# A change to a kernel

A Trainium2 kernel in raw Bass. Each change is traced through the code before it is run; then its result is given, and at the end why.

## The inputs

From the reference program:

~~~python
D_MODEL = 1024
BATCH = 1
SEQ = 128
DEPTH = 2
DEC_BATCH = 1
DEC_SEQ = 512
PAST_LEN = 256
GRID_W = 64
Q_BLOCK = 128
ROPE_THETA = 10000.0
EPS = 1e-6
N_MOD = 6
HEAD_DIM = 64
MIX_W = D_MODEL
MLA_HEADS = 6
MLA_NOPE = 32
MLA_ROPE = 32
MLA_V = 64
KV_RANK = 128
GQA_HEADS = 6
GQA_KV_HEADS = 2
GQA_GROUP = GQA_HEADS // GQA_KV_HEADS
DIFF_HEADS = 4
DIFF_QK = 32
DIFF_V = 64
MLA_W = MLA_HEADS * MLA_V
GQA_W = GQA_HEADS * HEAD_DIM
DIFF_W = DIFF_HEADS * DIFF_V
IN_SIZES = (MLA_HEADS * (MLA_NOPE + MLA_ROPE), KV_RANK, MLA_ROPE,
            GQA_HEADS * HEAD_DIM, GQA_KV_HEADS * HEAD_DIM, GQA_KV_HEADS * HEAD_DIM,
            DIFF_HEADS * 2 * DIFF_QK, DIFF_HEADS * 2 * DIFF_QK, DIFF_HEADS * DIFF_V)
IN_COLS = sum(IN_SIZES)
N_GROUPS = 4
EXPERTS_PER_GROUP = 4
N_EXPERTS = N_GROUPS * EXPERTS_PER_GROUP
TOP_K = 2
D_FF_EXPERT = 256
kernel_name = 'hybrid_diffusion_prefix_trunk_step'
~~~

The reference program's inputs, by name, type and shape:

~~~text
x_prompt: float32 [1, 128, 1024]
x_sample: float32 [1, 512, 1024]
c: float32 [1, 1024]
cache_mla_ckv: float32 [1, 2, 256, 128]
cache_mla_krope: float32 [1, 2, 256, 32]
cache_gqa_k: float32 [1, 2, 256, 2, 64]
cache_gqa_v: float32 [1, 2, 256, 2, 64]
cache_diff_k: float32 [1, 2, 256, 4, 2, 32]
cache_diff_v: float32 [1, 2, 256, 4, 64]
c_ctx: float32 [1024]
norm1_g: float32 [2, 1024]
norm2_g: float32 [2, 1024]
w_mod: float32 [2, 1024, 6144]
b_mod: float32 [2, 6144]
w_in: float32 [2, 1024, 1952]
mla_kv_norm_g: float32 [2, 128]
mla_w_uk: float32 [2, 128, 6, 32]
mla_w_uv: float32 [2, 128, 6, 64]
gqa_q_norm_g: float32 [2, 64]
gqa_k_norm_g: float32 [2, 64]
diff_lambda: float32 [2, 4, 32]
diff_norm_g: float32 [2, 64]
w_out: float32 [2, 1024, 1024]
moe_w_group: float32 [2, 1024, 4]
moe_b_group: float32 [2, 4]
moe_w_router: float32 [2, 1024, 16]
moe_b_router: float32 [2, 16]
moe_w_gate: float32 [2, 16, 1024, 256]
moe_w_up: float32 [2, 16, 1024, 256]
moe_w_down: float32 [2, 16, 256, 1024]
final_norm_g: float32 [1024]
~~~

## The kernel

This version passes the check below. Parts that the changes do not touch are left out, as marked.

~~~python
from contextlib import ExitStack, nullcontext
import numpy as np
import concourse.bass as bass
from concourse import mybir
F32 = mybir.dt.float32
I32 = mybir.dt.int32
ALU = mybir.AluOpType
ACT = mybir.ActivationFunctionType
AX = mybir.AxisListType
P = 128
D = 1024
KC = D // P
DEPTH = 2
T_CTX, T_LAT, PAST = 128, 512, 256
NT = (T_CTX + T_LAT) // P
EPS = 1e-6
GRID_W = 64
ROPE_THETA = 10000.0
RANK = 128
HM, HG, GKV, GJ, HD = 6, 6, 2, 3, 4
FF = 256
# ... lines 22 to 30 stand in the diff
KCOL = [0, 128, 768, 256, 384, 512, 640]
SEEN = [0, 1, 3, 4, 5, 6]
KEYS = NU * P
# ... lines 34 to 48 left out
    return 512 + 128 * (u - 6), 576 + 128 * (u - 6)
WO_COLS = [(0, 384), (384, 768), (768, 1024)]
# ... lines 51 to 66 stand in the diff
SLOT_AT = {u[:3]: u[3] for u in USES}
USE_BEFORE = [max((h for h in range(g) if USES[h][3] == u[3]), default=None) for g, u in enumerate(USES)]
USE_CUM = [16 * sum({"moe": 0, "out": 4}.get(v[0], 1) for v in USES[:g + 1] if v[3] == u[3])
           for g, u in enumerate(USES)]
def trunk(nc, a, o):
# ... lines 72 to 77 left out
    with ctx:
        def sb(name, cols, dt=F32):
            return ctx.enter_context(nc.sbuf_tensor(name, [P, cols], dt))
        def sem(name):
            return ctx.enter_context(nc.semaphore(name))
        x = sb("x", NT * D)
        hT_region = sb("hT_region", KC * NT * P)
        ring = sb("ring", RING * 4096)
        arena = sb("arena", 6 * KEYS + NU * 768 + NT * D)
        qT = sb("qT", 2 * D)
# ... lines 88 to 108 left out
        cond_e = sb("cond_e", KC * 2)
        silu_c = sb("silu_c", KC * 2)
# ... lines 111 to 134 stand in the diff
        slot = [ring[:, s * 4096:(s + 1) * 4096] for s in range(RING)]
        kT = arena[:, 0:6 * KEYS].rearrange("p (j n) -> p j n", j=6)
        V0 = 6 * KEYS
        V = arena[:, V0:V0 + NU * 768].rearrange("p (u n) -> p u n", u=NU)
        Q0 = V0 + NU * 768
# ... lines 140 to 150 stand in the diff
               for s in range(2)]
        y_in = [[v[:, 1024 * k:1024 * (k + 1)] for k in range(2)]
                for v in (hT_region[:, 0:2048], hT_region[:, 2048:4096], arena[:, V0 + 4 * 768:V0 + 4 * 768 + 2048],
# ... lines 154 to 170 left out
        hidT = [work[:, 1024 + 256 * s:1024 + 256 * (s + 1)].rearrange("p (c n) -> p c n", c=2)
# ... lines 172 to 174 left out
        inv9 = small[:, 30:39]
        lam4 = small[:, 86:90]
        lam = small[:, 90:91]
# ... lines 178 to 183 stand in the diff
            if j < MOD_FIRST:
                r = 32 * (j // 2)
# ... lines 186 to 192 left out
        def mod_bank(j):
            return 2 + j % 2 if j < MOD_FIRST else 1 + 2 * (j % 2)
# ... lines 195 to 202 stand in the diff
        s_cond = sem("s_cond")
        s_modbias = sem("s_modbias")
# ... lines 205 to 214 left out
        s_hg = [[sem(f"s_hg{l}_{s}") for s in range(2)] for l in range(DEPTH)]
        s_yout = [[sem(f"s_yout{l}_{s}") for s in range(2)] for l in range(DEPTH)]
        s_yin = [sem(f"s_yin{t}") for t in range(NT)]
        s_fill = sem("s_fill")
# ... lines 219 to 224 left out
        mod_evac = sem("mod_evac")
# ... lines 226 to 241 left out
        qt_done = sem("qt_done")
# ... lines 243 to 261 left out
        wo_done = sem("wo_done")
# ... lines 263 to 277 left out
        r_rows = sem("r_rows")
        idx_ready = sem("idx_ready")
        experts_ready = sem("experts_ready")
        gt_done = [sem(f"gt_done{l}") for l in range(DEPTH)]
        gt_evac_d = [sem(f"gt_evac_d{l}") for l in range(DEPTH)]
        gt_evac_a = [sem(f"gt_evac_a{l}") for l in range(DEPTH)]
        gu_done = [sem(f"gu_done{l}") for l in range(DEPTH)]
        sig_done = [sem(f"sig_done{l}") for l in range(DEPTH)]
        hid_ready = [sem(f"hid_ready{l}") for l in range(DEPTH)]
        ht_done = [sem(f"ht_done{l}") for l in range(DEPTH)]
        ht_evac = [sem(f"ht_evac{l}") for l in range(DEPTH)]
        dn_done = [sem(f"dn_done{l}") for l in range(DEPTH)]
# ... lines 290 to 304 left out
        def key_norm_rows(pool, l, t, rsqrt):
            pool.wait_ge(ss9_ready, l * NT + t + 1)
            rsqrt(rs9, ss9, 9).then_inc(rs9_ready, 1)
            if t == 0:
# ... lines 309 to 311 left out
                for dst, src in (
# ... lines 313 to 318 left out
                    pool.dma_start(dst, src).then_inc(s_ctxout, 16)
        def y_copy_a(act, l, i):
            with if_used(act, i):
                act.wait_ge(dn_done[l], i + 1)
                y_buffer_free(act, l, i)
                act.activation(y_out[i % 2][:, 512:1024], ps[:, 6, :], ACT.Copy).then_inc(y_evac_a[l], 1)
        def y_buffer_free(eng, l, i):
            if i >= 2:
                eng.wait_ge(s_yout[l][i % 2], 16 * (i // 2))
# ... lines 328 to 336 stand in the diff
            RT[0] += n
            return v
        def v3(v, n):
            return v.rearrange("p (t n) -> p t n", n=n)
        def v4(v):
            return v.rearrange("p (t g e) -> p t g e", t=NT, g=NGRP)
        r_gm, r_gs, r_gex, r_gtop = rt(5), rt(20), rt(20), rt(5)
        r_t1, r_t2, r_t3, r_og = rt(20), rt(20), rt(5), rt(20)
# ... lines 345 to 354 stand in the diff
        @block.sync
        def _(sp):
            for k, src in enumerate((a["c_ctx"], a["c"][0])):
                sp.dma_start(cond[:, k * KC:(k + 1) * KC], src.rearrange("(p c) -> p c", c=KC)).then_inc(s_cond, 16)
            def slot_free(g):
                uk, ul, ui, _ = USES[USE_BEFORE[g]]
                if uk == "mod":
                    sp.wait_ge(mod_done, ul * N_MOD + ui + 1)
                elif uk == "in":
                    sp.wait_ge(z_done, ul * 4 * NT + 4 * (NT - 1) + ui + 1)
                    if ui == 3:
# ... lines 366 to 408 stand in the diff
                if kind == "in" and i < 2 and l >= 1:
                    sp.wait_ge(s_yin[i], l * 32)
                if USE_BEFORE[g] is not None:
                    slot_free(g)
                if kind == "out":
                    c0, c1 = WO_COLS[i]
                    wo, dst = a["w_out"][l], to[:, 0:KC * (c1 - c0)].rearrange("p (c n) -> p c n", c=KC)
                    for rows, p0, c_ in ((wo[0:384], 0, 0), (wo[384:576], 0, 3), (wo[576:768], 64, 3),
# ... lines 417 to 419 left out
                        sp.dma_start(dst[p0:p0 + np_, c_:c_ + nc_, :],
                                     rows.rearrange("(c p) n -> p c n", p=np_)[:, :, c0:c1]
                                     ).then_inc(w_landed[at], 16)
                    continue
                name, (c0, c1) = {"mod": ("w_mod", (i * 512, (i + 1) * 512)), "in": ("w_in", BLK[min(i, 3)])}[kind]
                sp.dma_start(to[:, 0:KC * (c1 - c0)].rearrange("p (c n) -> p c n", c=KC),
                             a[name][l].rearrange("(p c) n -> p c n", c=KC)[:, :, c0:c1]
                             ).then_inc(w_landed[at], 16)
        @block.gpsimd
        def _(pool):
            dma = pool.dma_start
            for v in (ident[:], wuk[:], sel64[:], k_tok[:]):
# ... lines 432 to 461 stand in the diff
            pool.memset(sel64[64:128, 1:2], 1.0 / 64)
            pool.drain()
            pool.sem_inc(c_const, 1)
            dma(x_t[0], a["x_prompt"][0]).then_inc(s_x0, 16)
            roots = [0]
            def rsqrt(out, v, n):
                pool.tensor_scalar(v, v, EPS, None, ALU.add).then_inc(eps_in, 1)
# ... lines 469 to 518 left out
            pool.wait_ge(w_landed[0], 32)
# ... lines 520 to 525 stand in the diff
                for k in range(2):
                    dma(mod_rows[l, k], a["b_mod"][l]).then_inc(s_modbias, 16)
            for l in range(DEPTH):
# ... lines 529 to 557 left out
                def rows(dst, j):
                    for k in range(2):
                        dma(dst[:, k, :], row_b(mod_rows[l, k, j * D:(j + 1) * D], D)
                            ).then_inc(s_bcast, 16)
                for t in range(NT - 1):
                    squares(t)
# ... lines 564 to 571 stand in the diff
                dma(gate1l, row_b(mod_rows[l, 1, 2 * D:3 * D], D)).then_inc(s_gate1, 16)
                rows(b2b, 3)
# ... lines 574 to 576 left out
                dma(gate2c, row_b(mod_rows[l, 0, 5 * D:6 * D], D)).then_inc(s_gate2, 16)
                for t in range(NT):
# ... lines 579 to 581 left out
                    dma(h_rows[t * P:(t + 1) * P, :], h2).then_inc(s_hout, 16)
                pool.wait_ge(slots_ready, l + 1)
# ... lines 584 to 595 stand in the diff
                        if i < 2:
                            pool.wait_ge(wo_done, l * 15 + 15)
# ... lines 598 to 602 left out
                        ).then_inc(s_hg[l][i % 2], 16)
                    if i >= 3:
                        y_store(i - 3)
                    if i == 1:
                        if l + 1 < DEPTH:
                            pool.wait_ge(modT_done, 2 * l + 4)
                        dma(gate2l, row_b(mod_rows[l, 1, 5 * D:6 * D], D)).then_inc(s_gate2, 16)
                        if l + 1 == DEPTH:
                            dma(gain_f, row_b(a["final_norm_g"], D)).then_inc(s_final, 16)
                    if 3 <= i < 9 and l + 1 < DEPTH:
# ... lines 613 to 621 stand in the diff
                            out=y_in[t][k], out_offset=None, in_=y_rows,
                            in_offset=bass.IndirectOffsetOnAxis(ap=slots_i[:, k * NT + t:k * NT + t + 1], axis=0)
# ... lines 624 to 628 left out
            def y_leaves(t):
                pool.wait_ge(f_out, t + 1)
                dst = o["y_prompt"][0] if t == 0 else o["y_sample"][0, (t - 1) * P:t * P, :]
# ... lines 632 to 641 left out
        def _(act):
# ... lines 643 to 651 left out
            def norm1_sums(l, t):
# ... lines 653 to 660 left out
                act.activation(xn[t % 2], x_t[t], ACT.Square, scale=D ** -0.5,
                               accum_out=ss1[:, t:t + 1]).then_inc(ss1_ready, 1)
# ... lines 663 to 682 left out
            def final_sums(t):
                act.wait_ge(x_ready, (DEPTH - 1) * NT + t + 1)
                act.activation(work[:, 1024 * (t % 2):1024 * (t % 2 + 1)], x_t[t], ACT.Square, scale=D ** -0.5,
                               accum_out=ssf[:, t:t + 1]).then_inc(f_ss, 1)
                act.drain()
            for l in range(DEPTH):
# ... lines 689 to 735 left out
                def probs(k, m):
# ... lines 737 to 741 left out
                    act.activation(v, v, ACT.Exp, bias=negm[:, 2 * (k % 3) + m:2 * (k % 3) + m + 1], scale=-1.0,
                                   accum_out=sums[:, c:c + 1]).then_inc(exp_done, 1)
# ... lines 744 to 803 left out
                def rows_in(i):
                    with if_used(act, i):
                        act.wait_ge(gt_done[l], i + 1)
                        if i >= 2:
                            act.wait_ge(gu_done[l], i - 1)
                        act.activation(hgT[i % 2][:, 4:8, :], ps[:, 1, :].rearrange("p (c n) -> p c n", c=4),
                                       ACT.Copy).then_inc(gt_evac_a[l], 1)
# ... lines 811 to 844 left out
        def _(dve):
# ... lines 846 to 870 left out
            for l in range(DEPTH):
# ... lines 872 to 1019 left out
                def difference(k):
# ... lines 1021 to 1029 left out
                    to = p1
                    if p in (6, 8):
                        to = dbuf if t else dctx
# ... lines 1033 to 1078 left out
                def x_add(t, b):
                    c0, c1 = WO_COLS[b]
# ... lines 1081 to 1087 stand in the diff
                    tt(x_t[t][:, c0:c1], x_t[t][:, c0:c1], xo_tmp[:, 0:c1 - c0], ALU.add).then_inc(xo_done, 1)
                    dve.drain()
# ... lines 1090 to 1153 left out
                tt(r_d, r_m2, r_m1, ALU.subtract).then_inc(r_sub, 1)
                first_of(v3(r_es2, 4), r_m2, r_o2)
                for O_, o_ in ((r_O1, r_o1), (r_O2, r_o2)):
                    tt(v4(O_), v3(r_og, 4).unsqueeze(3).to_broadcast([P, NT, NGRP, EPG]),
# ... lines 1158 to 1168 stand in the diff
                dve.drain()
# ... lines 1170 to 1199 stand in the diff
                red(r_sl[:, 0:NT], v3(r_O1, NE), AX.X, ALU.add)
                red(r_sl[:, NT:2 * NT], v3(r_O2, NE), AX.X, ALU.add)
# ... lines 1202 to 1208 stand in the diff
                tt(tile_hot, by_tile(r_tl), tiles, ALU.is_ge)
                dve.drain()
                red(r_tl, tile_hot, AX.X, ALU.add)
# ... lines 1212 to 1217 left out
                tt(place_hot, r_sl.unsqueeze(2).to_broadcast([P, 2 * NT, P]),
                   lane[:].unsqueeze(1).to_broadcast([P, 2 * NT, P]), ALU.is_equal)
                tok = tok_id[:].unsqueeze(2).to_broadcast([P, NT, N_ET])
# ... lines 1221 to 1226 stand in the diff
                dve.drain()
                tt(r_den, r_den, r_gtop, ALU.mult)
                dve.drain()
# ... lines 1230 to 1237 stand in the diff
                        if i >= 2:
                            dve.wait_ge(gu_done[l], i - 1)
                        cp(hgT[i % 2][:, 0:4, :], ps[:, 0, :].rearrange("p (c n) -> p c n", c=4)).then_inc(gt_evac_d[l], 1)
# ... lines 1241 to 1253 left out
                def hiddenT(i):
                    with if_used(dve, i):
                        dve.wait_ge(ht_done[l], i + 1)
                        if i >= 2:
                            dve.wait_ge(dn_done[l], i - 1)
                        cp(hidT[i % 2], ps[:, 4, 0:FF].rearrange("p (c n) -> p c n", c=2)).then_inc(ht_evac[l], 1)
                def y_copy(i):
                    with if_used(dve, i):
                        dve.wait_ge(dn_done[l], i + 1)
                        y_buffer_free(dve, l, i)
                        cp(y_out[i % 2][:, 0:512], ps[:, 5, :]).then_inc(y_evac_d[l], 1)
                load_tiles_used(dve, l)
                rows_in(0)
# ... lines 1267 to 1276 stand in the diff
                    add_experts(l, t)
# ... lines 1278 to 1282 left out
        def _(pe):
            mm = pe.matmul
# ... lines 1285 to 1303 left out
            def mod_T(l):
# ... lines 1305 to 1307 left out
                for j in range(2):
                    if j == 1:
                        pe.wait_ge(modT_done, 2 * l + 1)
                    for c in range(KC):
                        at = 2 * (KC * j + c)
# ... lines 1313 to 1342 left out
            for l in range(DEPTH):
                w_slots = {}
                def landed(kind, i):
# ... lines 1346 to 1583 left out
                def rows_T(i):
                    with if_used(pe, i):
                        pe.wait_ge(s_hg[l][i % 2], 16 * (i // 2 + 1))
                        if i >= 1:
                            pe.wait_ge(gt_evac_d[l], i)
                            pe.wait_ge(gt_evac_a[l], i)
                        else:
                            pe.wait_ge(xo_done, l * 15 + 15)
                        for c in range(KC):
# ... lines 1593 to 1611 stand in the diff
                        if i >= 1:
                            pe.wait_ge(ht_evac[l], i)
                        for c in range(2):
                            last = tr(ps[:, 4, c * P:(c + 1) * P], hid[i % 2][:, c:FF:2])
# ... lines 1616 to 1639 stand in the diff
                        down(i - 1)
# ... lines 1641 to 1649 left out
def _rope_table():
# ... lines 1651 to 1654 left out
    row, col = (n // GRID_W).astype(np.float32), (n % GRID_W).astype(np.float32)
# ... lines 1656 to 1668 left out
def kernel(**inputs):
# ... lines 1670 to 1672 left out
    arrays, a, o = {}, {}, {}
# ... lines 1674 to 1679 stand in the diff
    for name, shape in _OUTS:
        o[name] = nc.dram_tensor(f"out_{name}", shape, F32, kind="ExternalOutput").ap()
# ... lines 1682 to 1684 left out
~~~

## The check

Each version is built for the chip and then run in the instruction-level simulator with its race detector on. The run must end, and the outputs must be finite and agree with the reference within bounds. A version can fail by a data race, a semaphore race, a deadlock, NaN or inf, wrong values, a read of memory that it has not written, or a refusal by the build. The simulator fills memory that was never written with NaN and refuses most reads of bytes that still belong to an earlier tile.

## Change 1, to the kernel above

~~~diff
--- before.py
+++ after.py
@@ -22,9 +22,13 @@
 NE, NGRP, EPG = 16, 4, 4
 BLK = [(0, 512), (512, 928), (928, 1440), (1440, 1952)]
 N_PAIR = 2 * NT * P
-N_ET = (N_PAIR + NE * (P - 1)) // P
+HALF = P // 2
+N_ET = ((N_PAIR + NE * HALF) // HALF - 1 + 1) // 2
+N_HALF = 2 * N_ET
+C_MAX = NT * P // HALF
 N_SLOT = N_ET * P
 MIN_ET = -(-N_PAIR // P)
+EI_SLOT, EI_NEW, EI_A, EI_FORM, EI_USED = N_HALF, 2 * N_HALF, 3 * N_HALF, 3 * N_HALF + N_ET, 4 * N_HALF
 N_SMALL_IN = 20
 N_SMALL_FIRST = 12
 NU = 2 + NT
@@ -51,16 +55,30 @@
 RING = 4
 N_MOD = 12
 MOD_FIRST = 4
+LATE = (3, 2, 0, 1)
+EVEN_SLOTS = (LATE[0], LATE[2])
+def step_tables():
+    at = [LATE[x % RING] for x in range(NE)] + [0]
+    a, form = [], []
+    for x in range(NE):
+        odd, even = (x, x + 1) if x % 2 else (x + 1, x)
+        a += [at[x], at[odd]]
+        form += [2, EVEN_SLOTS.index(LATE[even % RING])]
+    out = np.zeros((2, 2, NE), np.float32)
+    for k, g in enumerate((a, form)):
+        for x in range(NE - 1):
+            out[k, 1, x] = g[2 * x + 1] - g[2 * x]
+            out[k, 0, x] = g[2 * x + 2] - g[2 * x + 1]
+    return out
 def ring_uses():
-    late = (3, 2, 0, 1)
     uses = [("mod", 0, j, j) for j in range(MOD_FIRST)]
     for l in range(DEPTH):
         uses += [("in", l, b, b) for b in range(len(BLK))]
         uses += [("mod", l, j, (j - MOD_FIRST) % 3) for j in range(MOD_FIRST, N_MOD)]
         uses += [("out", l, b, (b + N_MOD - MOD_FIRST) % 3) for b in range(len(WO_COLS))]
         if l + 1 < DEPTH:
-            uses += [("mod", l + 1, j, late[j]) for j in range(MOD_FIRST)]
-        uses += [("moe", l, i, late[i % RING]) for i in range(N_ET)]
+            uses += [("mod", l + 1, j, LATE[j]) for j in range(MOD_FIRST)]
+        uses += [("moe", l, e, LATE[e]) for e in range(RING)]
     return uses
 USES = ring_uses()
 USE_AT = {u[:3]: g for g, u in enumerate(USES)}
@@ -111,24 +129,20 @@
         modrow = sb("modrow", 2 * 512)
         modcol = sb("modcol", 2 * 2 * KC)
         small = sb("small", 160)
-        negh = sb("negh", 16)
         sums = sb("sums", 2 * MAPS)
-        fac = sb("fac", 16)
         rec1 = sb("rec1", 4)
         msv = sb("msv", 4)
         negm = sb("negm", 6)
         coef = sb("coef", 2)
         desc = sb("desc", 4)
-        k128 = sb("k128", NT)
-        le = sb("le", NE * NE)
         lt = sb("lt", NT * NT)
-        iota_t = sb("iota_t", N_ET)
         rout_w = sb("rout_w", 2 * NT)
         tok_id = sb("tok_id", NT)
         lane = sb("lane", P)
+        lane_w = sb("lane_w", 64)
         slots_i = sb("slots_i", 2 * NT, I32)
         idx = sb("idx", N_ET, I32)
-        experts_i = sb("experts_i", N_ET + 1, I32)
+        experts_i = sb("experts_i", EI_USED + 1, I32)
         ps = ctx.enter_context(nc.psum_tensor("ps", [P, 8, 512], F32))
         x_t = [x[:, t * D:(t + 1) * D] for t in range(NT)]
         hT = hT_region[:].rearrange("p (c n) -> p c n", c=KC)
@@ -140,11 +154,11 @@
         q_tok = [arena[:, Q0 + t * D:Q0 + (t + 1) * D] for t in range(NT)]
         gate1c, gate1l = arena[:, 1024:2048], arena[:, 0:1024]
         b2b = arena[:, 2048:4096].rearrange("p (k n) -> p k n", k=2)
-        gate2c = arena[:, 4096:5120]
+        gate2c = qT[:, 0:D]
         gain_f = arena[:, 0:1024]
-        gain_b = q_tok[1]
+        gain_b = q_tok[4]
         a2b = arena[:, Q0 + 2 * D:Q0 + 4 * D].rearrange("p (k n) -> p k n", k=2)
-        w_dn = [arena[:, 9216 + 2048 * s:9216 + 2048 * (s + 1)] for s in range(2)]
+        DN0 = 4096
         y_out = [arena[:, 13312 + 1024 * s:13312 + 1024 * (s + 1)] for s in range(2)]
         hg = [hT_region[:, 1024 * s:1024 * (s + 1)] for s in range(2)]
         hgT = [hT_region[:, 2048 + 1024 * s:2048 + 1024 * (s + 1)].rearrange("p (c n) -> p c n", c=KC)
@@ -178,6 +192,12 @@
         neglam = small[:, 91:92]
         ss2, rs2 = small[:, 104:109], small[:, 109:114]
         ssf, rsf = small[:, 114:119], small[:, 119:124]
+        fac, negh = small[:, 39:55], small[:, 55:71]
+        slot_step = small[:, 124:140]
+        by_step = lane_w[:, 0:64].rearrange("p (k n) -> p k n", k=2)
+        k64 = small[:, 140:150]
+        iota_t = lane[:, 0:N_HALF]
+        two = lane[:, 0:N_HALF:2]
         k_view = [k_tok[:, 640 * s:640 * (s + 1)] for s in range(2)]
         gate2l = modrow[:, 0:D]
         def mod_rows_of(j):
@@ -195,8 +215,10 @@
         mod_c = modcol[:].rearrange("p (j k c) -> p j k c", j=2, k=2)
         silu_v = silu_c[:].rearrange("p (k c) -> p k c", k=2)
         w_landed = [sem(f"w_landed{s}") for s in range(RING)]
+        wgu_first = [sem(f"wgu_first{e}") for e in range(RING)]
+        wd_first = [sem(f"wd_first{e}") for e in range(RING)]
         wgu_landed = [[sem(f"wgu_landed{l}_{s}") for s in range(RING)] for l in range(DEPTH)]
-        wd_landed = [[sem(f"wd_landed{l}_{s}") for s in range(2)] for l in range(DEPTH)]
+        wd_landed = [[sem(f"wd_landed{l}_{s}") for s in range(RING)] for l in range(DEPTH)]
         s_setup_dma = sem("s_setup_dma")
         s_small = sem("s_small")
         s_vcache = sem("s_vcache")
@@ -328,9 +350,13 @@
         tiles_used = {}
         def load_tiles_used(eng, l):
             eng.wait_ge(experts_ready, l + 1)
-            tiles_used[eng] = eng.value_load(experts_i[0:1, N_ET:N_ET + 1], min_val=MIN_ET, max_val=N_ET)
+            tiles_used[eng] = eng.value_load(experts_i[0:1, EI_USED:EI_USED + 1], min_val=MIN_ET, max_val=N_ET)
         def if_used(eng, i):
             return eng.If(tiles_used[eng] > i) if i >= MIN_ET else nullcontext()
+        def else_inc(eng, i, signal, by):
+            if i >= MIN_ET:
+                with eng.Else():
+                    eng.sem_inc(signal, by)
         RT = [0]
         def rt(n, base=work):
             v = base[:, RT[0]:RT[0] + n]
@@ -345,10 +371,13 @@
         r_sel, r_es, r_m1, r_m2, r_o1, r_o2 = rt(80), rt(20), rt(5), rt(5), rt(20), rt(20)
         r_es2, r_d, r_ex2, r_den = rt(20), rt(5), rt(5), rt(5)
         r_O1, r_O2, r_M = rt(80), rt(80), rt(80)
-        r_cn, r_rank, r_big, r_add = rt(80), rt(80), rt(400), rt(80)
+        r_cn, r_rank, r_big, r_add = rt(80), rt(80), rt(N_HALF * NE), rt(80)
         r_c, r_nt, r_incl, r_excl = rt(16), rt(16), rt(16), rt(16)
-        r_sl, r_tl, r_ex = rt(2 * NT), rt(2 * NT), rt(N_ET)
+        r_sl, r_tl, r_ex = rt(2 * NT), rt(2 * NT), rt(N_HALF)
+        r_at, r_one, r_two, r_used = rt(N_HALF), rt(N_HALF), rt(N_ET), rt(1)
+        r_par, r_lim, r_steps, r_le = rt(NE // 2), rt(NE), rt(2 * N_ET), rt(NE * NE)
         assert RT[0] <= 2048
+        r_wide = hT_region[:, 4352:4352 + N_HALF * NE]
         tile_hot = hT_region[:, 2048:2048 + 2 * NT * N_ET].rearrange("p (k i) -> p k i", i=N_ET)
         pair_tok = hT_region[:, 2560:2560 + 2 * NT * N_ET].rearrange("p (k i) -> p k i", i=N_ET)
         place_hot = hT_region[:, 3072:3072 + 2 * NT * P].rearrange("p (k n) -> p k n", n=P)
@@ -366,43 +395,53 @@
                         sp.wait_ge(pv_done, (ul + 1) * NUT)
                 elif uk == "out":
                     sp.wait_ge(wo_done, ul * 15 + 3 * (NT - 1) + ui + 1)
-                elif USES[g][0] == "moe":
-                    sp.wait_ge(gu_done[ul], ui + 1)
                 else:
-                    for tile in range(ui % RING, ui + 1, RING):
-                        if tile >= MIN_ET - RING:
-                            with if_used(sp, tile):
-                                sp.wait_ge(gu_done[ul], tile + 1)
-            def tile_expert(l, i):
-                return sp.snap(l * NE + sp.value_load(experts_i[0:1, i:i + 1], min_val=0, max_val=NE - 1))
-            def down_weights(l, i):
-                with if_used(sp, i):
-                    if i >= 2:
-                        sp.wait_ge(dn_done[l], i - 1)
-                    else:
-                        sp.wait_ge(wo_done, l * 15 + 15)
-                    sp.dma_start(w_dn[i % 2].rearrange("p (c n) -> p c n", c=2),
-                                 a["moe_w_down"].rearrange("l e (p c) n -> (l e) p c n", c=2)[tile_expert(l, i)]
-                                 ).then_inc(wd_landed[l][i % 2], 16)
+                    sp.wait_ge(gu_done[ul], N_ET)
+            def gate_up_weights(l, e, to, landed):
+                dst = to.rearrange("p (c k n) -> p c k n", c=KC, k=2)
+                for k, name in enumerate(("moe_w_gate", "moe_w_up")):
+                    sp.dma_start(dst[:, :, k, :], a[name].rearrange("l e (p c) f -> (l e) p c f", c=KC)[e]
+                                 ).then_inc(landed, 16)
+            def down_weights(l, e, to, landed):
+                sp.dma_start(to.rearrange("p (c n) -> p c n", c=2),
+                             a["moe_w_down"].rearrange("l e (p c) n -> (l e) p c n", c=2)[e]).then_inc(landed, 16)
+            def first_of_expert(u):
+                return sp.If(sp.value_load(experts_i[0:1, EI_NEW + u:EI_NEW + u + 1], min_val=0, max_val=1) > 0)
+            def expert_and_slot(l, u):
+                e = sp.value_load(experts_i[0:1, u:u + 1], min_val=0, max_val=NE - 1)
+                at = sp.value_load(experts_i[0:1, EI_SLOT + u:EI_SLOT + u + 1], min_val=0, max_val=RING - 1)
+                return sp.snap(l * NE + e), at
+            def gate_up_of_step(l, i):
+                sp.wait_ge(gu_done[l], i - 1)
+                for u in (2 * i, 2 * i + 1):
+                    with first_of_expert(u):
+                        e, at = expert_and_slot(l, u)
+                        gate_up_weights(l, e, ring[:, bass.ds(sp.snap(at * 4096), 4096)], wgu_landed[l][u % RING])
+                    with sp.Else():
+                        sp.sem_inc(wgu_landed[l][u % RING], 32)
+            def down_of_step(l, i):
+                sp.wait_ge(dn_done[l], i - 1)
+                for u in (2 * i, 2 * i + 1):
+                    with first_of_expert(u):
+                        e, at = expert_and_slot(l, u)
+                        down_weights(l, e, arena[:, bass.ds(sp.snap(at * 2048 + DN0), 2048)], wd_landed[l][u % RING])
+                    with sp.Else():
+                        sp.sem_inc(wd_landed[l][u % RING], 16)
             for g, (kind, l, i, at) in enumerate(USES):
-                if kind == "moe" and i == 0:
-                    load_tiles_used(sp, l)
-                if kind == "moe" and i == 1:
-                    sp.wait_ge(s_hg[l][0], 16)
                 to = slot[at]
                 if kind == "moe":
-                    with if_used(sp, i):
-                        slot_free(g)
-                        dst = to.rearrange("p (c k n) -> p c k n", c=KC, k=2)
-                        e = tile_expert(l, i)
-                        for k, name in enumerate(("moe_w_gate", "moe_w_up")):
-                            sp.dma_start(dst[:, :, k, :],
-                                         a[name].rearrange("l e (p c) f -> (l e) p c f", c=KC)[e]
-                                         ).then_inc(wgu_landed[l][i % RING], 16)
-                    if i >= 1:
-                        down_weights(l, i - 1)
-                    if i == N_ET - 1:
-                        down_weights(l, i)
+                    slot_free(g)
+                    gate_up_weights(l, l * NE + i, to, wgu_first[i])
+                    if i == 0:
+                        sp.wait_ge(wo_done, l * 15 + 15)
+                    down_weights(l, l * NE + i, arena[:, DN0 + 2048 * at:DN0 + 2048 * (at + 1)], wd_first[i])
+                    if i == RING - 1:
+                        sp.wait_ge(experts_ready, l + 1)
+                        for step in range(2, N_ET + 1):
+                            if step < N_ET:
+                                gate_up_of_step(l, step)
+                            if step > 2:
+                                down_of_step(l, step - 1)
                     continue
                 if kind == "in" and i == 0 and l == 0:
                     sp.wait_ge(w_landed[2], 16)
@@ -432,30 +471,29 @@
                 pool.memset(v, 0.0)
             pool.memset(tri[:], 1.0)
             pool.memset(ones[:], 1.0)
-            pool.memset(le[:], 1.0)
             pool.memset(lt[:], 1.0)
-            pool.memset(negh[:], -0.5)
+            pool.memset(negh, -0.5)
             pool.memset(inv9[:, 0:1], 1.0 / RANK)
             pool.memset(inv9[:, 1:9], 1.0 / 64)
             pool.iota(desc[:], pattern=[[-1, 4]], base=4, channel_multiplier=0,
                       allow_small_or_imprecise_dtypes=True)
-            pool.iota(k128[:], pattern=[[P, NT]], base=0, channel_multiplier=0,
+            pool.iota(k64, pattern=[[HALF, C_MAX]], base=0, channel_multiplier=0,
                       allow_small_or_imprecise_dtypes=True)
-            pool.iota(iota_t[:], pattern=[[1, N_ET]], base=0, channel_multiplier=0,
-                      allow_small_or_imprecise_dtypes=True)
+            for e in range(RING):
+                pool.memset(slot_step[:, e:NE:RING], float(LATE[(e + 1) % RING] - LATE[e]))
             pool.iota(tok_id[:], pattern=[[P, NT]], base=0, channel_multiplier=1,
                       allow_small_or_imprecise_dtypes=True)
             pool.iota(lane[:], pattern=[[1, P]], base=0, channel_multiplier=0,
                       allow_small_or_imprecise_dtypes=True)
             pool.drain()
+            pool.memset(k64[:, 0:1], -1.0)
+            pool.memset(slot_step[:, NE - 1:NE], 0.0)
             pool.affine_select(out=ident[:], in_=ident[:], compare_op=ALU.not_equal, fill=1.0, base=0,
                                pattern=[[-1, P]], channel_multiplier=1)
             pool.affine_select(out=tri[:], in_=tri[:], compare_op=ALU.is_gt, fill=0.0, base=0,
                                pattern=[[1, P]], channel_multiplier=-1)
             pool.affine_select(out=lt[:], in_=lt[:], compare_op=ALU.is_gt, fill=0.0, base=0,
                                pattern=[[1, NT], [-1, NT]], channel_multiplier=0)
-            pool.affine_select(out=le[:], in_=le[:], compare_op=ALU.is_ge, fill=0.0, base=0,
-                               pattern=[[1, NE], [-1, NE]], channel_multiplier=0)
             pool.drain()
             pool.memset(sel64[0:64, 0:1], 1.0 / 64)
             pool.drain()
@@ -520,6 +558,8 @@
             dma(x[:, D:].rearrange("p (t n) -> p t n", t=NT - 1),
                 a["x_sample"][0].rearrange("(t p) n -> p t n", p=P)).then_inc(s_setup_dma, 16)
             norm1_root(0, 1)
+            dma(by_step[0:1, :, :].rearrange("p k n -> p (k n)"),
+                a["step_tables"].rearrange("k m e -> (k m e)").unsqueeze(0)).then_inc(s_fill, 16)
             small_loads(0, N_SMALL_FIRST, N_SMALL_IN)
             value_loads(0)
             for l in range(DEPTH):
@@ -564,8 +604,10 @@
                     factors(t)
                     if t == 2:
                         pool.wait_ge(qt_done, l * 2 * NT + 8)
+                        rows(a2b, 4)
+                    if t == 3:
+                        pool.wait_ge(qt_done, l * 2 * NT + 10)
                         dma(gain_b, row_b(a["norm2_g"][l], D)).then_inc(s_bcast, 16)
-                        rows(a2b, 4)
                 pool.wait_ge(s_done, (l + 1) * NS)
                 pool.wait_ge(s_ctxout, l * 96 + 96)
                 dma(gate1c, row_b(mod_rows[l, 0, 2 * D:3 * D], D)).then_inc(s_gate1, 16)
@@ -584,12 +626,13 @@
                 pool.wait_ge(idx_ready, l + 1)
                 pool.wait_ge(s_hout, l * 80 + 80)
                 if l == 0:
-                    pool.wait_ge(s_fill, 16)
+                    pool.wait_ge(s_fill, 32)
                 def y_store(i):
                     with if_used(pool, i):
                         pool.wait_ge(y_evac_d[l], i + 1)
                         pool.wait_ge(y_evac_a[l], i + 1)
                         dma(y_rows[i * P:(i + 1) * P, :], y_out[i % 2]).then_inc(s_yout[l][i % 2], 16)
+                    else_inc(pool, i, s_yout[l][i % 2], 16)
                 load_tiles_used(pool, l)
                 for i in range(N_ET):
                     with if_used(pool, i):
@@ -613,9 +656,8 @@
                         small_loads(l + 1, N_SMALL_IN * (i - 3) // 6, N_SMALL_IN * (i - 2) // 6)
                 for i in range(N_ET - 3, N_ET):
                     y_store(i)
-                for i in range(MIN_ET - 2, N_ET):
-                    with if_used(pool, i):
-                        pool.wait_ge(s_yout[l][i % 2], 16 * (i // 2 + 1))
+                for k in range(2):
+                    pool.wait_ge(s_yout[l][k], 16 * (N_ET // 2))
                 for t in range(NT):
                     for k in range(2):
                         pool.indirect_dma_start(
@@ -1081,7 +1123,7 @@
                     n = 3 * t + b
                     if n == 0:
                         dve.wait_ge(s_gate1, (l + 1) * 32)
-                        dve.wait_ge(s_fill, 16)
+                        dve.wait_ge(s_fill, 32)
                     dve.wait_ge(wo_done, l * 15 + n + 1)
                     tt(xo_tmp[:, 0:c1 - c0], ps[:, n % 4, 0:c1 - c0], (gate1l if t else gate1c)[:, c0:c1], ALU.mult)
                     dve.drain()
@@ -1158,11 +1200,13 @@
                        v3(o_, 4).unsqueeze(2).to_broadcast([P, NT, NGRP, EPG]), ALU.mult)
                 dve.drain()
                 tt(r_M, r_O1, r_O2, ALU.add).then_inc(r_mask, 1)
+                tt(r_le.rearrange("p (e s) -> p e s", e=NE), lane[:, 0:NE].unsqueeze(2).to_broadcast([P, NE, NE]),
+                   lane[:, 0:NE].unsqueeze(1).to_broadcast([P, NE, NE]), ALU.is_ge)
                 dve.wait_ge(r_count, l + 1)
                 cp(r_cn, ps[:, 6, 128:208])
                 cp(r_rank, ps[:, 6, 256:336])
                 dve.drain()
-                big4 = r_big.rearrange("p (t e s) -> p t e s", t=NT, e=NE)
+                big4 = r_big[:, 0:NT * NE * NT].rearrange("p (t e s) -> p t e s", t=NT, e=NE)
                 tt(big4, r_cn.rearrange("p (s e) -> p e s", e=NE).unsqueeze(1).to_broadcast([P, NT, NE, NT]),
                    v3(lt[:], NT).unsqueeze(2).to_broadcast([P, NT, NE, NT]), ALU.mult)
                 red(r_c, r_cn.rearrange("p (s e) -> p e s", e=NE), AX.X, ALU.add)
@@ -1170,30 +1214,43 @@
                 red(v3(r_add, NE), big4, AX.X, ALU.add)
                 dve.drain()
                 tt(r_rank, r_rank, r_add, ALU.add)
-                b3 = r_big[:, 0:NE * NT].rearrange("p (e s) -> p e s", e=NE)
-                tt(b3, r_c.unsqueeze(2).to_broadcast([P, NE, NT]),
-                   k128[:].unsqueeze(1).to_broadcast([P, NE, NT]), ALU.is_gt)
+                b3 = r_big[:, 0:NE * C_MAX].rearrange("p (e s) -> p e s", e=NE)
+                tt(b3, r_c.unsqueeze(2).to_broadcast([P, NE, C_MAX]),
+                   k64.unsqueeze(1).to_broadcast([P, NE, C_MAX]), ALU.is_gt)
                 dve.drain()
                 red(r_nt, b3, AX.X, ALU.add)
                 dve.drain()
                 b5 = r_big[:, 0:NE * NE].rearrange("p (e s) -> p e s", e=NE)
                 tt(b5, r_nt.unsqueeze(1).to_broadcast([P, NE, NE]),
-                   le[:].rearrange("p (e s) -> p e s", e=NE), ALU.mult)
+                   r_le.rearrange("p (e s) -> p e s", e=NE), ALU.mult)
                 dve.drain()
                 red(r_incl, b5, AX.X, ALU.add)
                 dve.drain()
-                b6 = r_big[0:1, 0:N_ET * NE].rearrange("p (i e) -> p i e", e=NE)
-                tt(b6, r_incl[0:1, :].unsqueeze(1).to_broadcast([1, N_ET, NE]),
-                   iota_t[0:1, :].unsqueeze(2).to_broadcast([1, N_ET, NE]), ALU.is_le)
                 tt(r_excl, r_incl, r_nt, ALU.subtract)
-                dve.drain()
-                red(r_ex[0:1, :], b6, AX.X, ALU.add)
-                stt(v3(r_rank, NE), r_excl.unsqueeze(1).to_broadcast([P, NT, NE]), float(P), v3(r_rank, NE),
-                    ALU.mult, ALU.add)
-                dve.drain()
-                cp(experts_i[0:1, N_ET:N_ET + 1], r_incl[0:1, NE - 1:NE])
-                dve.drain()
-                ts(experts_i[0:1, 0:N_ET], r_ex[0:1, :], float(NE - 1), None, ALU.min).then_inc(experts_ready, 1)
+                ts(r_par, r_incl[:, 0:NE:2], 0.5, None, ALU.mult)
+                dve.drain()
+                halves = lane[:, 0:N_ET + 1]
+                b7 = r_big[:, 0:NE // 2 * (N_ET + 1)].rearrange("p (e s) -> p e s", s=N_ET + 1)
+                tt(b7, r_par.unsqueeze(2).to_broadcast([P, NE // 2, N_ET + 1]),
+                   halves.unsqueeze(1).to_broadcast([P, NE // 2, N_ET + 1]), ALU.is_equal)
+                ts(r_lim[:, 0:NE:2], r_nt[:, 0:NE:2], float(HALF), -float(HALF), ALU.mult, ALU.add)
+                ts(r_lim[:, 1:NE:2], r_nt[:, 1:NE:2], 0.0, float(HALF), ALU.mult, ALU.add)
+                dve.drain()
+                red(r_par, b7, AX.X, ALU.add)
+                tt(v3(r_add, NE), v3(r_rank, NE), r_lim.unsqueeze(1).to_broadcast([P, NT, NE]), ALU.is_ge)
+                dve.drain()
+                ts(r_par, r_par, -float(HALF), float(HALF), ALU.mult, ALU.add)
+                dve.drain()
+                par2 = r_par.unsqueeze(1).unsqueeze(3).to_broadcast([P, NT, NE // 2, 2])
+                a4 = r_add.rearrange("p (t e k) -> p t e k", t=NT, k=2)
+                tt(a4, a4, par2, ALU.mult)
+                ts(r_excl, r_excl, float(HALF), None, ALU.mult)
+                dve.drain()
+                tt(r_excl[:, 1:NE:2], r_excl[:, 1:NE:2], r_par, ALU.subtract)
+                tt(r_rank, r_rank, r_add, ALU.add)
+                dve.drain()
+                tt(v3(r_rank, NE), v3(r_rank, NE), r_excl.unsqueeze(1).to_broadcast([P, NT, NE]), ALU.add)
+                dve.drain()
                 tt(r_O1, r_O1, r_rank, ALU.mult)
                 tt(r_O2, r_O2, r_rank, ALU.mult)
                 dve.drain()
@@ -1202,7 +1259,7 @@
                 dve.drain()
                 def by_tile(v):
                     return v.unsqueeze(2).to_broadcast([P, 2 * NT, N_ET])
-                tiles = iota_t[:].unsqueeze(1).to_broadcast([P, 2 * NT, N_ET])
+                tiles = iota_t[:, 0:N_ET].unsqueeze(1).to_broadcast([P, 2 * NT, N_ET])
                 cp(slots_i[:], r_sl).then_inc(slots_ready, 1)
                 ts(r_tl, r_sl, 1.0 / P, None, ALU.mult)
                 dve.drain()
@@ -1221,6 +1278,37 @@
                 for k in range(2):
                     last = tt(pair_tok[:, k * NT:(k + 1) * NT, :], tile_hot[:, k * NT:(k + 1) * NT, :], tok, ALU.mult)
                 last.then_inc(r_hot, 1)
+                b6 = r_big[0:1, :].rearrange("p (i e) -> p i e", e=NE)
+                row = slice(0, 1)
+                tt(b6, r_incl[row, :].unsqueeze(1).to_broadcast([1, N_HALF, NE]),
+                   iota_t[row, :].unsqueeze(2).to_broadcast([1, N_HALF, NE]), ALU.is_le)
+                ts(r_two[row, :], two[row, :], r_incl[row, NE - 1:NE], None, ALU.is_lt, ALU.add,
+                   accum_out=r_used[row, :])
+                dve.drain()
+                red(r_ex[row, :], b6, AX.X, ALU.add)
+                ts(experts_i[row, EI_USED:EI_USED + 1], r_used[row, :], 0.0, None, ALU.add)
+                b8 = r_big[row, :].rearrange("p (i n) -> p i n", n=2 * NE)
+                b9 = r_wide[row, :].rearrange("p (i n) -> p i n", n=2 * NE)
+                for k in range(2):
+                    dve.drain()
+                    tt(b9, b8, by_step[row, k, :].unsqueeze(1).to_broadcast([1, N_ET, 2 * NE]), ALU.mult)
+                    dve.drain()
+                    red(r_steps[row, k * N_ET:(k + 1) * N_ET], b9, AX.X, ALU.add)
+                dve.drain()
+                tt(b6, b6, slot_step[row, :].unsqueeze(1).to_broadcast([1, N_HALF, NE]), ALU.mult)
+                ts(r_ex[row, :], r_ex[row, :], float(NE - 1), None, ALU.min)
+                dve.drain()
+                red(r_at[row, :], b6, AX.X, ALU.add)
+                tt(r_one[row, 1:N_HALF], r_ex[row, 1:N_HALF], r_ex[row, 0:N_HALF - 1], ALU.subtract)
+                dve.drain()
+                ts(experts_i[row, EI_SLOT:EI_SLOT + N_HALF], r_at[row, :], float(LATE[0]), None, ALU.add)
+                cp(experts_i[row, 0:N_HALF], r_ex[row, :])
+                ts(experts_i[row, EI_A:EI_A + N_ET], r_steps[row, 0:N_ET], float(LATE[0]), None, ALU.add)
+                ts(experts_i[row, EI_FORM:EI_FORM + N_ET], r_steps[row, N_ET:2 * N_ET], 2.0, None, ALU.add)
+                stt(experts_i[row, EI_NEW + 1:EI_NEW + N_HALF], r_ex[row, 1:N_HALF], float(RING), r_one[row, 1:N_HALF],
+                    ALU.is_ge, ALU.mult).then_inc(experts_ready, 1)
+                dve.wait_ge(r_rows, l + 1)
+                cp(idx[:], ps[:, 6, 352:352 + N_ET]).then_inc(idx_ready, 1)
                 dve.wait_ge(r_exp, 2 * l + 2)
                 red(r_gtop, v3(r_gex, 4), AX.X, ALU.add)
                 ts(r_den, r_ex2, 1.0, None, ALU.add)
@@ -1230,8 +1318,6 @@
                 dve.reciprocal(rout_w[:, 0:NT], r_den)
                 dve.drain()
                 tt(rout_w[:, NT:2 * NT], rout_w[:, 0:NT], r_ex2, ALU.mult)
-                dve.wait_ge(r_rows, l + 1)
-                cp(idx[:], ps[:, 6, 352:352 + N_ET]).then_inc(idx_ready, 1)
                 def rows_in(i):
                     with if_used(dve, i):
                         dve.wait_ge(gt_done[l], i + 1)
@@ -1267,10 +1353,10 @@
                 for i in range(N_ET + 1):
                     if i >= 1:
                         hiddenT(i - 1)
+                    if i + 1 < N_ET:
+                        rows_in(i + 1)
                     if i < N_ET:
                         hidden(i)
-                    if i + 1 < N_ET:
-                        rows_in(i + 1)
                     if i >= 1:
                         y_copy(i - 1)
                 for t in range(2 if l + 1 < DEPTH else NT):
@@ -1593,19 +1679,34 @@
                             last = tr(ps[:, c // 4, (c % 4) * P:(c % 4 + 1) * P], hg[i % 2][:, c:D:KC])
                         last.then_inc(gt_done[l], 1)
                 def gate_up(i):
+                    form[i] = pe.value_load(experts_i[0:1, EI_FORM + i:EI_FORM + i + 1], min_val=0, max_val=2)
+                    a_at[i] = pe.value_load(experts_i[0:1, EI_A + i:EI_A + i + 1], min_val=0, max_val=RING - 1)
                     with if_used(pe, i):
-                        pe.wait_ge(wgu_landed[l][i % RING], 32 * (i // RING + 1))
-                        w = slot[SLOT_AT["moe", l, i]].rearrange("p (c n) -> p c n", c=KC)
-                        pe.wait_ge(gt_evac_d[l], i + 1)
-                        pe.wait_ge(gt_evac_a[l], i + 1)
-                        if i >= 2:
-                            pe.wait_ge(hid_ready[l], i - 1)
-                        elif l + 1 < DEPTH:
-                            pe.wait_ge(mod_evac, (l + 1) * N_MOD + MOD_FIRST)
-                        for c in range(KC):
-                            last = mm(ps[:, 2 + i % 2, :], hgT[i % 2][:, c, :], w[:, c, :],
-                                      start=(c == 0), stop=(c == KC - 1))
-                        last.then_inc(gu_done[l], 1)
+                        for u in (2 * i, 2 * i + 1):
+                            if u < RING:
+                                pe.wait_ge(wgu_first[u], 32 * (l + 1))
+                            else:
+                                pe.wait_ge(wgu_landed[l][u % RING], 32 * (u // RING))
+                        wa = ring[:, bass.ds(pe.snap(a_at[i] * 4096), 4096)].rearrange("p (c n) -> p c n", c=KC)
+                        g = ps[:, 2 + i % 2, :]
+                        h = hgT[i % 2]
+                        def of_two(b):
+                            wb = slot[b].rearrange("p (c n) -> p c n", c=KC)
+                            for c in range(KC):
+                                mm(g[0:HALF, :], h[:, c, 0:HALF], wa[:, c, :], start=(c == 0), stop=(c == KC - 1))
+                                last = mm(g[HALF:P, :], h[:, c, HALF:P], wb[:, c, :],
+                                          start=(c == 0), stop=(c == KC - 1))
+                            last.then_inc(gu_done[l], 1)
+                        with pe.If(form[i] > 1):
+                            for c in range(KC):
+                                last = mm(g, h[:, c, :], wa[:, c, :], start=(c == 0), stop=(c == KC - 1))
+                            last.then_inc(gu_done[l], 1)
+                        with pe.Else():
+                            with pe.If(form[i] > 0):
+                                of_two(EVEN_SLOTS[1])
+                            with pe.Else():
+                                of_two(EVEN_SLOTS[0])
+                    else_inc(pe, i, gu_done[l], 1)
                 def hidden_T(i):
                     with if_used(pe, i):
                         pe.wait_ge(hid_ready[l], i + 1)
@@ -1616,24 +1717,47 @@
                         last.then_inc(ht_done[l], 1)
                 def down(i):
                     with if_used(pe, i):
-                        pe.wait_ge(wd_landed[l][i % 2], 16 * (i // 2 + 1))
+                        for u in (2 * i, 2 * i + 1):
+                            if u < RING:
+                                pe.wait_ge(wd_first[u], 16 * (l + 1))
+                            else:
+                                pe.wait_ge(wd_landed[l][u % RING], 16 * (u // RING))
                         pe.wait_ge(ht_evac[l], i + 1)
                         if i >= 1:
                             pe.wait_ge(y_evac_d[l], i)
                             pe.wait_ge(y_evac_a[l], i)
-                        w = w_dn[i % 2].rearrange("p (c n) -> p c n", c=2)
-                        for k in range(2):
-                            for c in range(2):
-                                last = mm(ps[:, 5 + k, :], hidT[i % 2][:, c, :], w[:, c, k * 512:(k + 1) * 512],
-                                          start=(c == 0), stop=(c == 1))
-                        last.then_inc(dn_done[l], 1)
+                        wa = arena[:, bass.ds(pe.snap(a_at[i] * 2048 + DN0), 2048)].rearrange("p (c n) -> p c n", c=2)
+                        h = hidT[i % 2]
+                        def of_two(b):
+                            wb = arena[:, DN0 + 2048 * b:DN0 + 2048 * (b + 1)].rearrange("p (c n) -> p c n", c=2)
+                            for k in range(2):
+                                y = ps[:, 5 + k, :]
+                                for c in range(2):
+                                    cols = slice(k * 512, (k + 1) * 512)
+                                    mm(y[0:HALF, :], h[:, c, 0:HALF], wa[:, c, cols], start=(c == 0), stop=(c == 1))
+                                    last = mm(y[HALF:P, :], h[:, c, HALF:P], wb[:, c, cols],
+                                              start=(c == 0), stop=(c == 1))
+                            last.then_inc(dn_done[l], 1)
+                        with pe.If(form[i] > 1):
+                            for k in range(2):
+                                for c in range(2):
+                                    last = mm(ps[:, 5 + k, :], h[:, c, :], wa[:, c, k * 512:(k + 1) * 512],
+                                              start=(c == 0), stop=(c == 1))
+                            last.then_inc(dn_done[l], 1)
+                        with pe.Else():
+                            with pe.If(form[i] > 0):
+                                of_two(EVEN_SLOTS[1])
+                            with pe.Else():
+                                of_two(EVEN_SLOTS[0])
+                    else_inc(pe, i, dn_done[l], 1)
                 load_tiles_used(pe, l)
+                form, a_at = {}, {}
                 rows_T(0)
                 for i in range(N_ET + 1):
+                    if i < N_ET:
+                        gate_up(i)
                     if i >= 1:
                         hidden_T(i - 1)
-                    if i < N_ET:
-                        gate_up(i)
                     if i + 1 < N_ET:
                         rows_T(i + 1)
                     if i >= 1:
@@ -1674,6 +1798,7 @@
     given = {name: np.ascontiguousarray(inputs[name]) for name in _INS}
     given["rope_table"] = _rope_table()
     given["layer_consts"] = _layer_consts()
+    given["step_tables"] = step_tables()
     for name, v in given.items():
         arrays[f"in_{name}"] = v
         a[name] = nc.dram_tensor(f"in_{name}", v.shape, mybir.dt.from_np(v.dtype), kind="ExternalInput").ap()
~~~

### Trace

1. Hunks in the diff's order.
 - Constants: `N_ET`, `N_HALF`, and offsets into `experts_i`.
 - `LATE`, `step_tables` and `ring_uses`: four "moe" uses per layer.
 - Buffers: `negh` and `fac` move into `small`; `le`, `k128` and `iota_t` go; `lane_w` is new; `gate2c` moves to `qT`, `gain_b` to `q_tok[4]`, and the down weights to arena 4096 on.
 - Semaphores: `wgu_first`, `wd_first`, and four `wd_landed` per layer.
 - `else_inc`; router scratch `rt`.
 - SP: preload of experts 0..3, then loads per step.
 - Pool: constants, `by_step` load, `gain_b` wait, `s_yout` totals.
 - DVE: half-tile routing, `experts_i` fields, `rows_in` ahead of `hidden`.
 - PE: `gate_up` and `down` with two forms, `gate_up` ahead of `hidden_T`.

2. Sizes. `N_PAIR` is 1280 and `HALF` is 64. `N_ET` is (2304 // 64 - 1 + 1) // 2 = 18 and `N_HALF` is 36. The field starts are 36, 72, 108, 126 and 144, so `experts_i` has 145 columns and the fields do not overlap. The scratch runs 50, 115, 265, 300, 540, 1356, 1420, 1476, 1567, 1883, which is under the asserted 2048. The largest `r_big` view is 36 * 16 = 576, its exact size. `r_wide` ends at 4352 + 576 = 4928 of 5120. These close.

3. Arena. `V0` is 5376 and `Q0` is 10752. The four down slots cover 4096 to 12288, and `y_out` covers 13312 to 15360. Does `gain_b`, now 14848 to 15872, hit `y_out[1]` at 14336 to 15360? It serves norm 2, before the routing, while `y_out` is written after the expert matmuls; `a2b` (12800 to 14848) has the same lifetime. The early down loads wait for `wo_done` at `l * 15 + 15`, when attention has finished with V and the queries. No fault is found here.

4. Slot reuse on SP. Could the load for expert e overwrite expert e-4 while it is in use? `k64[:, 0:1]` is -1, so every expert has at least one half. If e first appears at half u, e-4 ends at u-4 or earlier, thus at step i-2 or earlier. `gate_up_of_step` has `sp.wait_ge(gu_done[l], i - 1)`, which is step i-2 finished. For i = 2, experts 0..3 are already preloaded. The line closes it. It also keeps u and u+4 from sharing `wgu_landed` in flight: u = 8 is issued at step 4, after `gu_done` 3, and step 2 had waited for u = 4.

5. Store totals. Even and odd steps number 9 each, so `16 * (N_ET // 2)` = 144 is met by stores and `else_inc` together. A skipped step U+1 increments the parity of U-1 only after `y_store(U-1)` waited for `y_evac_d` and `y_evac_a`, hence after the last buffer wait on that parity. This closes.

6. PSUM in the half form. `g[0:HALF, :]` and `g[HALF:P, :]` share bank 2 + i % 2, both with `start=(c == 0)`, interleaved. Could one start clear the other's sums? The Trainium skill's page "PSUM — Partial Sum Buffer" says the clear covers the bank on the 32-partition quadrants written, and that groups in different quadrants are independent. Partitions 0..63 and 64..127 are different quadrants, so this closes.

7. `gate_up` on PE, line by line. The removed lines are `pe.wait_ge(gt_evac_d[l], i + 1)`, `pe.wait_ge(gt_evac_a[l], i + 1)`, the `hid_ready` wait and the `mod_evac` wait, besides the weight wait. The new body waits only for `wgu_first[u]` or `wgu_landed[l][u % RING]`, then reads `h = hgT[i % 2]`.

 Bank reuse first: does gate_up(2) overwrite bank 2 before hidden(0) has read it? In the previous trip hidden_T(0) waited for `hid_ready` 1 on the same queue. That one closes.

8. Who orders the reads of `hgT`? DVE writes `hgT[i % 2][:, 0:4, :]` and then increments `gt_evac_d`; ACT writes chunks 4 to 7 and increments `gt_evac_a`. Both start only after `gt_done` i + 1, from the transposes of rows_T(i).

 For i = 0, PE issues rows_T(0), then gate_up(0): two value loads, waits `wgu_first[0]` and `wgu_first[1]` at 32 * (l + 1), then the matmuls on `hgT[0]`. The preload that raises `wgu_first` depends on `slot_free`, an earlier use of the ring, and not on the row copies. Nothing else in gate_up(0) waits for DVE or ACT.

9. Could a neighbouring wait cover later trips? In trip 4 the queue holds gate_up(4), hidden_T(3), rows_T(5), down(3). The transposes for tile 4 came in trip 3, where rows_T(4) waited for `gt_evac_d` 4, that is, the copies of tiles 0..3. The counts of copy 5, which fills `hgT[0]` for tile 4, are first waited for by rows_T(5), behind gate_up(4). down(2), between rows_T(4) and gate_up(4), waits for `ht_evac` 3 and `y_evac` 2. On DVE, hiddenT(2) comes before rows_in(4), so `ht_evac` does not imply the copy. On the last used trip the waits ahead of gate_up are the same.

 So the matmuls read `hgT` unordered with both writers. The architecture page of the Trainium skill says the engines run in parallel and are ordered only by semaphores. The columns hold earlier data (`tile_hot` and `place_hot` occupy 2048 onward), so the bytes have been written, but by other work.

10. `mod_evac`. In layer 0, gate_up(0) and gate_up(1) write banks 2 and 3, which `mod_bank` gives to j = 0..3 of the next layer. The dropped wait was the one that named those evacuations in `gate_up`; other covering waits may lie in lines left out. Secondary.

11. `dn_done` in skipped steps. With U steps used, down(U) does `pe.sem_inc` in its Else. Between down(U-1) and it no PE wait remains, so `y_copy(U-1)`, waiting for `dn_done` U, could be met by that increment. The PSUM page warns that a sequencer increment may fire before earlier matmuls complete. For `gu_done`, down(U-2) waits for `ht_evac` U-1, whose transposes follow gate_up(U-1), so that one is ordered. The `dn_done` case is a possible semaphore race, met late in the layer and only when U is below 18.

12. DVE order. Trip i has hiddenT(i-1), rows_in(i+1), hidden(i); PE issues gate_up(i), hidden_T(i-1), rows_T(i+1). Each wait looks back along that order, so no cycle appears in the printed lines.

13. Weighing. The unguarded read of `hgT` is met in layer 0 at the first expert step, on every schedule and independent of the routing. The `dn_done` ambiguity comes later and depends on the routing. Wrong values would follow, but the detector should report the unordered SBUF accesses first. The forecast is a data race on `hgT` between PE and the DVE and ACT copies.

Verdict before the run: it fails with a data race (chance of passing: 4 in 100).

### Result

The version failed with a data race.

~~~text
RaceCondition: Single-core race (core 0)
WRITE(hT_region) without proper synchronization with prior op READ(hT_region) which is PE instruction #2152, but this WRITE is only synchronized with PE instructions through #2151.
Prior Instruction I-15439 :  PE Matmult out=[dt.float32@ps_set+1024:[[4096, 128], [1, 512]]] in=[dt.float32@ring_set:R[PE_tmp_15437][[16384, 128], [1, 512]], dt.float32@hT_region_set+2048:[[5120, 128], [1, 128]]] start_tensor_calc=True stop_tensor_calc=False tile_size=(128, 128) tile_position=(0, 0) 
Current Instruction I-10500 : DVE TensorCopy wait:S[gt_done0]>=1 out=[dt.float32@hT_region_set+2048:[[5120, 128], [1, 512]]] in=[dt.float32@ps_set:[[4096, 128], [1, 512]]]  update:S[gt_evac_d0]++1
~~~

## Trying a fix

Steps 7 to 9 found it: PE matmul #2152 is the first of gate_up(0), and the copy behind `gt_done0` >= 1 fills `hgT[0]` at column 2048, ordered only through transpose #2151. Steps 10 and 11 name `mod_evac` and the `dn_done` Else, mended too.

~~~diff
--- before.py
+++ after.py
@@ -1688,4 +1688,8 @@
                             else:
                                 pe.wait_ge(wgu_landed[l][u % RING], 32 * (u // RING))
+                        pe.wait_ge(gt_evac_d[l], i + 1)
+                        pe.wait_ge(gt_evac_a[l], i + 1)
+                        if i < 2 and l + 1 < DEPTH:
+                            pe.wait_ge(mod_evac, (l + 1) * N_MOD + MOD_FIRST)
                         wa = ring[:, bass.ds(pe.snap(a_at[i] * 4096), 4096)].rearrange("p (c n) -> p c n", c=KC)
                         g = ps[:, 2 + i % 2, :]
@@ -1750,5 +1754,8 @@
                             with pe.Else():
                                 of_two(EVEN_SLOTS[0])
-                    else_inc(pe, i, dn_done[l], 1)
+                    if i >= MIN_ET:
+                        with pe.Else():
+                            pe.wait_ge(dn_done[l], i)
+                            pe.sem_inc(dn_done[l], 1)
                 load_tiles_used(pe, l)
                 form, a_at = {}, {}
~~~

Both copies of tile i are now waited for before its matmuls read `hgT`. They depend on rows_T(i), queued one trip earlier, so the new order of PE and DVE closes no cycle in the printed lines. The `mod_evac` wait stands where it stood before, and `dn_done` always reaches i before a skipped down(i). The main risk is a second fault in the new routing fields, the nested forms or the moved buffers that the first race hid. Chance of passing: 72 in 100.

The patched version stopped with an error in the simulator.

~~~text
RuntimeError: Attempt to update semaphore #149 s_yout0_1 but it's being used by a software dma
~~~

### A second try, on top of the first

The run passed the place of the first race, so that race is gone, and a fault that it hid now shows. Semaphore #149, `s_yout0_1`, counts the stores of odd steps in layer 0. `y_store` issues them from Pool, so they are software DMAs, each adding 16. The change added `else_inc(pool, i, s_yout[l][i % 2], 16)`, by which the Pool sequencer updates the same semaphore in a skipped step, and the simulator refuses that. Step 5 checked the sum of 144 and the order of a skipped step's increment, not this. This repair leaves `s_yout` to the DMAs alone. The total of `16 * (N_ET // 2)` then cannot be met when steps are skipped, so the earlier waits, one per used step from `MIN_ET - 2` on, must return with it. `y_buffer_free` counts used steps only. The other printed `sem_inc` calls in an Else serve PE semaphores, or SP loads, which are not software DMAs.

~~~diff
--- before.py
+++ after.py
@@ -633,5 +633,4 @@
                         pool.wait_ge(y_evac_a[l], i + 1)
                         dma(y_rows[i * P:(i + 1) * P, :], y_out[i % 2]).then_inc(s_yout[l][i % 2], 16)
-                    else_inc(pool, i, s_yout[l][i % 2], 16)
                 load_tiles_used(pool, l)
                 for i in range(N_ET):
@@ -657,6 +656,7 @@
                 for i in range(N_ET - 3, N_ET):
                     y_store(i)
-                for k in range(2):
-                    pool.wait_ge(s_yout[l][k], 16 * (N_ET // 2))
+                for i in range(MIN_ET - 2, N_ET):
+                    with if_used(pool, i):
+                        pool.wait_ge(s_yout[l][i % 2], 16 * (i // 2 + 1))
                 for t in range(NT):
                     for k in range(2):
~~~

Only stores now raise `s_yout`, and step i is the store that brings its parity to 16 * (i // 2 + 1). At least ten steps are used, so the waits from step 8 on cover the last store of both parities before the gathers, as in the passing kernel. No wait asks for a skipped store. What remains is risk from later code not yet reached: layer 1, the final outputs, or an SP increment that shares a semaphore with its loads. Chance of passing: 77 in 100.

The patched version passed the check.

The run confirms both patches together; the patched version was not run on a chip. The two `gt_evac` waits cure the race, and `s_yout` is again raised by stores alone. Of what the change set out to do, the fixed store total of 144 is given up, replaced by waits per used step; the start of the matmuls before their row copies end was the fault itself. No run tested the `mod_evac` wait or the `dn_done` wait alone, so neither is proven needed; the first rests on left-out lines.

## Why change 1 failed

The rule of step 9 decides the race: engines run in parallel and are ordered only by semaphores. Before the change, the `gt_evac_d` and `gt_evac_a` waits at i + 1 in `gate_up` protected these reads. A chip would be harmed: PE could multiply bytes left by earlier work.

The second rule comes from the simulator's refusal: a semaphore that a software DMA is using may not be updated by a sequencer's increment. Before the change nothing but the stores raised `s_yout`, and Pool waited only for used steps.

The trace in hindsight. The forecast was right. Steps 7 and 8 decided it and hold: the waits removed from `gate_up`, and no other wait that covers the row copies between `rows_T(0)` and the matmuls of gate_up(0). Step 5's "This closes" does not hold. It checked the totals and the order of a skipped step's increment after the last buffer wait, but did not ask whether Pool's `sem_inc` and software DMAs may share one `s_yout` semaphore; the second run answered that they may not.

Step 11's `dn_done` doubt is not settled by either message. The patched version keeps the increment and puts a wait for a count of i before it, so that it follows the counted matmuls. Step 10's `mod_evac` wait is likewise restored; its need rests on left-out lines. Step 3 rested partly on left-out uses.

To carry over. When an instruction group is rewritten for new operands, list every wait of the removed block and find, for each operand still read, here `hgT`, the line that now orders its writer on another engine before the read. When an increment is added for a skipped step, check also what else raises that semaphore.
